# A change to a kernel

A Trainium2 kernel in Tile. Each change is traced through the code before it is run; then its result is given, and at the end why.

## The inputs

From the reference program:

~~~python
D_MODEL = 1024
BATCH = 1
SEQ = 512
DEPTH = 1
DEC_BATCH = 1
DEC_SEQ = 64
PAST_LEN = 512
CHUNK = 64
D_A = D_MODEL
D_B = D_MODEL
CONV_A_WIDTH = 3
CONV_B_WIDTH = 31
D_FF = 2816
D_IN = 3 * D_A + 2 * D_B + 2 * D_MODEL
EPS = 1e-6
kernel_name = "hybrid_streaming_conv_encoder_step"
_drawn_inputs = setup_inputs
def setup_inputs(seed: int = 0) -> dict:
    key = jax.random.key(seed)
    k = jax.random.split(key, 24)
    f32 = jnp.float32
    def nrm(kk, shape, scale):
        return jax.random.normal(kk, shape, f32) * scale
    def gain(kk, shape):
        return 1.0 + 0.02 * jax.random.normal(kk, shape, f32)
    L = DEPTH
    return {
        "x_prompt": nrm(k[0], (BATCH, SEQ, D_MODEL), 1.0),
        "x_sample": nrm(k[1], (DEC_BATCH, DEC_SEQ, D_MODEL), 1.0),
        "cache_conv_a": nrm(k[2], (L, DEC_BATCH, CONV_A_WIDTH - 1, D_A), 1.0),
        "cache_conv_b": nrm(k[3], (L, DEC_BATCH, CONV_B_WIDTH - 1, D_B), 1.0),
        "ffn1_norm": gain(k[4], (L, D_MODEL)),
        "ffn1_w_gate_up": nrm(k[5], (L, D_MODEL, 2 * D_FF), D_MODEL ** -0.5),
        "ffn1_w_down": nrm(k[6], (L, D_FF, D_MODEL), D_FF ** -0.5),
        "mix_norm": gain(k[7], (L, D_MODEL)),
        "w_in": nrm(k[8], (L, D_MODEL, D_IN), D_MODEL ** -0.5),
        "conv_a_w": nrm(k[9], (L, CONV_A_WIDTH, D_A), CONV_A_WIDTH ** -0.5),
        "conv_b_w": nrm(k[10], (L, CONV_B_WIDTH, D_B), CONV_B_WIDTH ** -0.5),
        "conv_b_bias": nrm(k[11], (L, D_B), 0.02),
        "conv_b_ln_g": gain(k[12], (L, D_B)),
        "conv_b_ln_b": nrm(k[13], (L, D_B), 0.02),
        "w_a_out": nrm(k[14], (L, D_A, D_MODEL), D_A ** -0.5),
        "w_b_out": nrm(k[15], (L, D_B, D_MODEL), D_B ** -0.5),
        "w_out": nrm(k[16], (L, D_MODEL, D_MODEL), D_MODEL ** -0.5),
        "ffn2_norm": gain(k[17], (L, D_MODEL)),
        "ffn2_w_gate_up": nrm(k[18], (L, D_MODEL, 2 * D_FF), D_MODEL ** -0.5),
        "ffn2_w_down": nrm(k[19], (L, D_FF, D_MODEL), D_FF ** -0.5),
        "final_norm": gain(k[20], (D_MODEL,)),
    }
def setup_inputs(seed=0):
    import zlib
    import numpy as np
    out = dict(_drawn_inputs(seed))
    spreads = {}
    factors = {'ffn1_norm': 4.79,
     'conv_b_bias': 5.01,
     'conv_b_ln_g': 46.387,
     'conv_b_ln_b': 45.075,
     'ffn2_norm': 8.0,
     'final_norm': 8.704,
     'cache_conv_a': 5.662}
    for name, (base, spread) in spreads.items():
        noise = np.random.default_rng([zlib.crc32(name.encode()), seed]).standard_normal(out[name].shape)
        drawn = base * np.exp(spread * noise) if base else spread * noise
        out[name] = __import__('jax').numpy.asarray(drawn.astype(out[name].dtype))
    for name, factor in factors.items():
        out[name] = (out[name] * factor).astype(out[name].dtype)
    return out
~~~

## The kernel

This version passes the check below.

~~~python
from contextlib import ExitStack
import concourse.bass as bass
import concourse.tile as tile
from concourse import mybir
from concourse._compat import with_exitstack
F32 = mybir.dt.float32
F32R = mybir.dt.float32r
I32 = mybir.dt.int32
AF = mybir.ActivationFunctionType
ALU = mybir.AluOpType
P = 128
D = 1024
KT = D // P
DFF = 2816
FT = DFF // P
SEQ = 512
DSEQ = 64
T = SEQ + DSEQ
H = T // 2
EPS = 1e-6
WA, WB = 3, 31
HA, HB = WA - 1, WB - 1
LA = HA + SEQ + HA + DSEQ
LB = HB + SEQ + HB + DSEQ
R_N1, R_NM, R_N2, R_NF = 0, 1, 2, 3
R_CA = 4
R_CB = R_CA + WA
R_BIAS = R_CB + WB
R_LG, R_LB = R_BIAS + 1, R_BIAS + 2
R_HA = R_LB + 1
R_HB = R_HA + HA
NPAR = R_HB + HB
NHIST = 2 * HB + 2 * HA
GROUPS = (range(0, FT // 2), range(FT // 2, FT))
LATE = range(5, KT)
HALVES = ((0, H), (H, T))
LATE_SPANS = (((0, 320),), ((320, T),))
FIRST_KS = (1, 3, 4)
WARM = 10
RS = 0.703952253
LN_AT = 4
POOL_TAPS = (4,) + 6 * (13,) + (9,)
class Ordered:
    def __init__(self, tc, engine):
        self.tc, self.engine = tc, engine
    def __getattr__(self, op):
        fn = getattr(self.engine, op)
        def call(*args, **kwargs):
            return self.tc.keep_in_program_order(fn(*args, **kwargs))
        return call
@with_exitstack
def tile_encoder_step(
    ctx: ExitStack,
    tc: tile.TileContext,
    x, params, ffn1_gu, ffn1_dn, w_in, w_a_out, w_b_out, w_out, ffn2_gu, ffn2_dn,
    y, hist,
):
    nc = tc.nc
    pe, dve, sca, pool = (
        Ordered(tc, e) for e in (nc.tensor, nc.vector, nc.scalar, nc.gpsimd)
    )
    cpool = ctx.enter_context(tc.tile_pool(name="cpool", bufs=1))
    wraw = ctx.enter_context(tc.tile_pool(name="wraw", bufs=3))
    wsp = ctx.enter_context(tc.tile_pool(name="wsp", bufs=3))
    act = ctx.enter_context(tc.tile_pool(name="act", bufs=38))
    conv = ctx.enter_context(tc.tile_pool(name="conv", bufs=KT))
    tmp = ctx.enter_context(tc.tile_pool(name="tmp", bufs=4))
    rpool = ctx.enter_context(tc.tile_pool(name="rpool", bufs=1))
    mmps = ctx.enter_context(tc.tile_pool(name="mmps", bufs=4, space=bass.MemoryType.PSUM))
    uid = [0]
    def nm(s):
        uid[0] += 1
        return f"{s}_{uid[0]}"
    def atile(dt=F32, n=T):
        return act.tile([P, 640], dt, tag="act", name=nm("act"))[:, :n]
    def wtile(tag, dt=F32, n=LB):
        return conv.tile([P, LB], dt, tag=tag, name=nm(tag), bufs=2)[:, :n]
    def ctile():
        return conv.tile([P, T], F32, tag="c", name=nm("c"))
    def ttile(dt=F32):
        return tmp.tile([P, T], dt, tag="tmp", name=nm("tmp"))
    def psum2():
        return mmps.tile([P, 2, 512], F32, tag="mm", name=nm("mm"))
    def halves(ap):
        return ap.rearrange("p (s n) -> p s n", s=2)
    def half(ap, s):
        return ap[:, s * H : (s + 1) * H]
    ones = cpool.tile([P, P], F32, tag="ones", name="ones")
    pool.memset(ones, 1.0)
    ones_r = cpool.tile([P, P], F32R, tag="ones_r", name="ones_r")
    eps = cpool.tile([P, 1], F32, tag="eps", name="eps")
    pool.memset(eps, EPS)
    prm_src = params.rearrange("p (r j) -> p r j", j=KT)
    gains = cpool.tile([P, R_CA, KT], F32, tag="gains", name="gains")
    sca.dma_start(gains, prm_src[:, :R_CA, :])
    prm = cpool.tile([P, NPAR - R_CA, KT], F32, tag="prm", name="prm")
    hst = cpool.tile([P, KT, NHIST], F32, tag="hst", name="hst")
    X = [cpool.tile([P, T], F32, tag=f"x{j}", name=f"x{j}") for j in range(KT)]
    def table(func):
        t = cpool.tile([P, 1], F32, tag="table", name=nm("table"))
        sca.activation(t, eps, func)
    sca.copy(ones_r, ones)
    warm = psum2()
    for _ in range(WARM):
        pe.matmul(warm[:, 0, :P], ones, ones, start=True, stop=True)
    def par(j, r, n=1):
        return gains[:, r : r + n, j] if r < R_CA else prm[:, r - R_CA : r - R_CA + n, j]
    class Stream:
        def __init__(self, ahead):
            self.src, self.ready, self.ahead, self.done = [], {}, ahead, 0
        def add(self, w, row0, k, col0, kept=False):
            ap = w[0, row0 : row0 + k * P, col0 : col0 + P].rearrange("(k p) n -> p k n", p=P)
            self.src.append((ap, k, kept))
            return len(self.src) - 1
        def prep(self, low=dve):
            n = self.done
            self.done += 1
            ap, k, kept = self.src[n]
            raw = wraw.tile([P, KT, P], F32, tag="raw", name=nm("raw"))[:, :k, :]
            nc.sync.dma_start(raw, ap)
            if kept:
                hi, lo = (
                    (atile(F32R, k * P) if kept is True else wtile(kept, F32R, k * P)).rearrange(
                        "p (k n) -> p k n", n=P
                    )
                    for _ in range(2)
                )
            else:
                hi, lo = (
                    wsp.tile([P, KT, P], F32R, tag=t, name=nm(t))[:, :k, :] for t in ("whi", "wlo")
                )
            sca.copy(hi, raw)
            low.tensor_tensor(lo, raw, hi.bitcast(F32), op=ALU.subtract)
            self.ready[n] = (hi, lo)
        def get(self, n):
            while self.done < min(len(self.src), n + 1 + self.ahead):
                self.prep()
            return self.ready.pop(n)
    ws = Stream(2)
    plan = {}
    def plan_tile(name, w, row0, ks, col0, kept=False):
        plan[name] = []
        for i, k in enumerate(ks):
            at = kept[i] if isinstance(kept, tuple) else kept
            plan[name].append(ws.add(w, row0, k, col0, kept=at))
            row0 += k * P
    FIRST = [("f1", "g", 0), ("f1", "u", 0), ("f1", "g", 1)]
    def gu_col(part, i):
        return i * P + (DFF if part == "u" else 0)
    def plan_ffn(f, gu, dn):
        for g, grp in enumerate(GROUPS):
            for i in grp:
                for part in "gu":
                    if (f, part, i) not in plan:
                        plan_tile((f, part, i), gu, 0, (KT,), gu_col(part, i))
            for j in range(KT):
                if f == "f2" and g == 1 and j in LATE:
                    ks, kept = (4, 4, 3), True if j < KT - 1 else ("w", "wp", "pt")
                else:
                    ks, kept = (6, 5), False
                plan_tile((f, "d", g, j), dn, grp[0] * P, ks, j * P, kept=kept)
    for name in FIRST:
        plan[name] = []
    row = 0
    for k in FIRST_KS:
        for name in FIRST:
            plan[name].append(ws.add(ffn1_gu, row, k, gu_col(*name[1:]), kept=True))
        row += k * P
    plan_ffn("f1", ffn1_gu, ffn1_dn)
    for j in range(KT):
        for b in (4, 3):
            plan_tile(("p", b, j), w_in, 0, (KT,), b * D + j * P)
    for j in range(KT):
        for b in (1, 2, 0):
            plan_tile(("p", b, j), w_in, 0, (KT,), b * D + j * P)
    for j in range(KT):
        plan_tile(("p", 5, j), w_in, 0, (KT,), 5 * D + j * P)
        plan_tile(("ya", j), w_a_out, 0, (KT,), j * P)
    for j in range(KT):
        plan_tile(("p", 6, j), w_in, 0, (KT,), 6 * D + j * P)
    for j in range(KT):
        plan_tile(("yb", j), w_b_out, 0, (KT,), j * P)
    for j in range(KT):
        plan_tile(("o", j), w_out, 0, (KT,), j * P)
    plan_ffn("f2", ffn2_gu, ffn2_dn)
    def mm(ps, w, kk, xs, first, last, spans=HALVES):
        (whi, wlo), (xh, xl) = w, xs
        for n, (a, b) in enumerate(((whi, xh), (whi, xl), (wlo, xh))):
            for s, (i, e) in enumerate(spans):
                pe.matmul(
                    ps[:, s, : e - i], a[:, kk, :], b[:, i:e],
                    start=first and n == 0, stop=last and n == 2,
                )
    def chunks(name):
        got = []
        for n in plan[name]:
            w = ws.get(n)
            got += [(w, kk) for kk in range(ws.src[n][1])]
        return got
    pool_taps, dve_taps = [], []
    portion = [0, 0, 0]
    def fill(n_dve, n_pool=0):
        for _ in range(min(n_pool, len(pool_taps))):
            if dve_taps and pool_taps[0][0] > dve_taps[0][0] + 1:
                break
            pool_taps.pop(0)[1]()
        for _ in range(min(n_dve, len(dve_taps))):
            if pool_taps and pool_taps[0][0] <= dve_taps[0][0]:
                break
            dve_taps.pop(0)[1]()
    early = {}
    def product(name, xs):
        if name in early:
            return early.pop(name)[:, :, :H]
        ps = psum2()
        fill(portion[0])
        k = 0
        for n in plan[name]:
            w = ws.get(n)
            for kk in range(ws.src[n][1]):
                mm(ps, w, kk, xs[k], k == 0, k == len(xs) - 1)
                k += 1
        fill(*portion[1:])
        return ps[:, :, :H]
    def high(v):
        hi = atile(F32R)
        sca.copy(hi, v)
        return hi
    def low(v, hi):
        lo = atile(F32R)
        dve.tensor_tensor(lo, v, hi.bitcast(F32), op=ALU.subtract)
        return lo
    def split(v):
        hi = high(v)
        return hi, low(v, hi)
    def split_scaled(v, g):
        hi, lo = atile(F32R), atile(F32R)
        sca.activation(hi, v, AF.Copy, scale=g)
        dve.scalar_tensor_tensor(lo, v, g, hi.bitcast(F32), op0=ALU.mult, op1=ALU.subtract)
        return hi, lo
    class Sum:
        def __init__(self):
            self.acc = rpool.tile([P, T], F32, tag="acc", name=nm("acc"), bufs=2)
            self.n, self.last, self.pending, self.terms = 0, None, [], None
        def square(self, v, by=sca, span=slice(0, T)):
            self.n += 1
            out = (self.acc if self.n == 1 else ttile())[:, span]
            if by is sca:
                by.activation(out, v[:, span], AF.Square)
            else:
                by.tensor_tensor(out, v[:, span], v[:, span], op=ALU.mult)
            if self.n == KT:
                self.last = out
            elif self.n > 1:
                self.pending.append((out, span))
        def add(self, e):
            if self.pending:
                v, span = self.pending.pop(0)
                e.tensor_tensor(self.acc[:, span], self.acc[:, span], v, op=ALU.add)
        def plain(self, v):
            self.n += 1
            if self.n == 1:
                pool.tensor_copy(self.acc, v)
            elif self.n < KT:
                pool.tensor_tensor(self.acc, self.acc, v, op=ALU.add)
            else:
                self.last = v
        def gather(self, span=slice(0, T)):
            acc, hi, lo = (v[:, span] for v in (self.acc, ttile(F32R), ttile(F32R)))
            dve.tensor_tensor(acc, acc, self.last, op=ALU.add)
            sca.copy(hi, acc)
            dve.tensor_tensor(lo, acc, hi.bitcast(F32), op=ALU.subtract)
            self.terms = [(ones_r, hi), (ones_r, lo)]
        def total(self, spans=HALVES):
            p = psum2()
            span = slice(spans[0][0], spans[-1][1])
            terms = self.terms or [(ones, self.acc[:, span]), (ones, self.last)]
            for s, (i, e) in enumerate(spans):
                for n, (one, v) in enumerate(terms):
                    pe.matmul(
                        p[:, s, : e - i], one, v[:, i - span.start : e - span.start],
                        start=n == 0, stop=n == 1,
                    )
            n = spans[0][1] - spans[0][0]
            return p[:, :, :n] if len(spans) == 2 else p[:, 0, :n]
    def rstd(total, spans=HALVES):
        a, t = ttile(), ttile()
        r = rpool.tile([P, T], F32, tag="r", name=nm("r"), bufs=2)
        tot = total.total(spans)
        span = slice(spans[0][0], spans[-1][1])
        dve.tensor_scalar(
            halves(a) if len(spans) == 2 else a[:, span], tot, 1.0 / D, EPS,
            op0=ALU.mult, op1=ALU.add,
        )
        each = [(r[:, i:e], a[:, i:e], t[:, i:e]) for i, e in spans]
        steps = (
            lambda y, a, t: dve.tensor_scalar(
                y.bitcast(I32), a.bitcast(I32), -0.5, 1595932665.0, op0=ALU.mult, op1=ALU.add
            ),
            lambda y, a, t: dve.scalar_tensor_tensor(
                t, y, -RS, y, op0=ALU.mult, op1=ALU.mult
            ),
            lambda y, a, t: dve.tensor_tensor(t, t, a, op=ALU.mult),
            lambda y, a, t: dve.scalar_tensor_tensor(
                y, t, 2.38924456 * RS, y, op0=ALU.add, op1=ALU.mult
            ),
            lambda y, a, t: dve.tensor_tensor(t, y, y, op=ALU.mult),
            lambda y, a, t: dve.tensor_tensor(a, t, a, op=ALU.mult),
            lambda y, a, t: dve.tensor_scalar(t, a, 0.375, -1.25, op0=ALU.mult, op1=ALU.add),
            lambda y, a, t: dve.tensor_tensor(t, t, a, op=ALU.mult),
            lambda y, a, t: dve.scalar_tensor_tensor(y, t, 1.875, y, op0=ALU.add, op1=ALU.mult),
        )
        for step in steps:
            for y, x, v in each:
                step(y, x, v)
        return r
    ss = Sum()
    xg = []
    def load(j):
        nc.sync.dma_start(X[j], x[j * P : (j + 1) * P, :])
    def begin(j):
        xg.append(split_scaled(X[j], par(j, R_N1)))
    def weights(lo=dve):
        for _ in FIRST:
            ws.prep(lo)
    def squares(*js):
        for j in js:
            ss.square(X[j], pool if j in (0, 2, 4) else sca)
    load(0)
    begin(0)
    squares(0)
    weights()
    load(1)
    begin(1)
    weights()
    load(2)
    load(3)
    begin(2)
    begin(3)
    squares(1, 2)
    weights(pool)
    for j in range(4, KT):
        load(j)
    ss.add(dve)
    ss.add(dve)
    squares(3)
    begin(4)
    begin(5)
    ss.add(dve)
    squares(5, 4)
    ss.add(dve)
    ss.add(dve)
    begin(6)
    begin(7)
    squares(6, 7)
    ss.add(dve)
    for _ in range(3):
        ws.prep(pool)
    nc.sync.dma_start(prm, prm_src[:, R_CA:, :])
    table(AF.Silu)
    first = {name: psum2() for name in FIRST}
    firstw = {}
    for name in FIRST:
        firstw[name] = []
        for n in plan[name]:
            w = ws.ready.pop(n)
            firstw[name] += [(w, kk) for kk in range(ws.src[n][1])]
    for k in range(KT):
        if k == KT - 1:
            R1 = rstd(ss)
        for name in FIRST:
            w, kk = firstw[name][k]
            mm(first[name], w, kk, xg[k], k == 0, k == KT - 1)
    early.update(first)
    def update(j, ps):
        dve.scalar_tensor_tensor(halves(X[j]), ps, 0.5, halves(X[j]), op0=ALU.mult, op1=ALU.add)
    def ffn(f, xg, sums, finish, R=None):
        for g, grp in enumerate(GROUPS):
            hs = []
            for i in grp:
                t = ttile()
                ps = product((f, "g", i), xg)
                if R is None:
                    R = rstd(sums)
                dve.tensor_tensor(halves(t), ps, halves(R), op=ALU.mult)
                sca.activation(t, t, AF.Silu)
                pool.tensor_tensor(t, t, R, op=ALU.mult)
                ps = product((f, "u", i), xg)
                dve.tensor_tensor(halves(t), ps, halves(t), op=ALU.mult)
                hs.append(split(t))
            if g == 0:
                for j in range(KT):
                    update(j, product((f, "d", g, j), hs))
            else:
                finish(hs)
    def finish1(hs):
        for j in range(KT):
            update(j, product(("f1", "d", 1, j), hs))
            nxg.append(split_scaled(X[j], par(j, R_NM)))
            nss.square(X[j])
            nss.add(pool)
    nss, nxg = Sum(), []
    ffn("f1", xg, ss, finish1, R1)
    ss, xg = nss, nxg
    ss.gather()
    def gated(name, xs, t, dst, h):
        ps = product(name, xs)
        for d0, s, n0, n in ((h, 0, 0, H), (h + H, 1, 0, SEQ - H), (2 * h + SEQ, 1, SEQ - H, DSEQ)):
            dve.tensor_tensor(
                dst[:, d0 : d0 + n], ps[:, s, n0 : n0 + n], t[:, s * H + n0 : s * H + n0 + n],
                op=ALU.mult,
            )
    def history(dst, h, j, r_h, col):
        pool.memset(dst[:, :h], 0.0)
        pool.tensor_copy(dst[:, h + SEQ : 2 * h + SEQ], par(j, r_h, h))
    def keep_history(src, h, length, j, col):
        pool.tensor_copy(hst[:, j, col : col + h], src[:, SEQ : SEQ + h])
        pool.tensor_copy(hst[:, j, col + h : col + 2 * h], src[:, length - h : length])
    lnsum = Sum()
    R = None
    C = []
    def taps_of(j, G):
        N = LB - HB
        w, n_pool = [], POOL_TAPS[j]
        def tap(k):
            gk, t = G[:, k : k + N], par(j, R_CB + k)
            n = k - n_pool
            if k == 0:
                w.append(wtile("wp", n=N))
                sca.activation(w[0], gk, AF.Identity, scale=t, bias=par(j, R_BIAS))
            elif n < 0:
                v = wtile("pt", n=N)
                sca.activation(v, gk, AF.Copy, scale=t)
                pool.tensor_tensor(w[0], w[0], v, op=ALU.add)
            elif n < 2:
                w.append(wtile("w", n=N))
                if n == 0:
                    dve.scalar_tensor_tensor(w[1], gk, t, w[0], op0=ALU.mult, op1=ALU.add)
                else:
                    dve.tensor_scalar(w[2], gk, t, None, op0=ALU.mult)
            else:
                v = w[1 + n % 2]
                dve.scalar_tensor_tensor(v, gk, t, v, op0=ALU.mult, op1=ALU.add)
        def total():
            c = ctile()
            for o, i, n in ((0, 0, SEQ), (SEQ, HB + SEQ, DSEQ)):
                dve.tensor_tensor(
                    c[:, o : o + n], w[1][:, i : i + n], w[2][:, i : i + n], op=ALU.add
                )
            lnsum.plain(c)
            C.append(c)
        for k in range(WB):
            (pool_taps if k < n_pool else dve_taps).append((j, lambda k=k: tap(k)))
        dve_taps.append((j, total))
    portion[:] = 1, 3, 3
    for j in range(KT):
        t = ttile()
        ps = product(("p", 4, j), xg)
        if R is None:
            R = rstd(ss)
        dve.tensor_tensor(halves(t), ps, halves(R), op=ALU.mult)
        sca.activation(t, t, AF.Sigmoid)
        pool.tensor_tensor(t, t, R, op=ALU.mult)
        G = atile(F32, LB)
        history(G, HB, j, R_HB, 0)
        gated(("p", 3, j), xg, t, G, HB)
        keep_history(G, HB, LB, j, 0)
        taps_of(j, G)
    R2 = rpool.tile([P, T], F32, tag="r2", name="r2")
    pool.tensor_tensor(R2, R, R, op=ALU.mult)
    AB = []
    for j in range(KT):
        portion[:] = 1, 2, 3
        t = ttile()
        ps = product(("p", 1, j), xg)
        dve.tensor_tensor(halves(t), ps, halves(R2), op=ALU.mult)
        G = atile(F32, LA)
        history(G, HA, j, R_HA, 2 * HB)
        portion[:] = 2, 2, 3
        gated(("p", 2, j), xg, t, G, HA)
        portion[:] = 1, 2, 3
        keep_history(G, HA, LA, j, 2 * HB)
        N = LA - HA
        w = atile(F32, N)
        sca.activation(w, G[:, 0:N], AF.Copy, scale=par(j, R_CA))
        for k in range(1, WA):
            dve.scalar_tensor_tensor(
                w, G[:, k : k + N], par(j, R_CA + k), w, op0=ALU.mult, op1=ALU.add
            )
        ps = product(("p", 0, j), xg)
        a = ttile()
        dve.tensor_tensor(halves(a), ps, halves(R), op=ALU.mult)
        for o, i, n in ((0, 0, SEQ), (SEQ, HA + SEQ, DSEQ)):
            dve.tensor_tensor(a[:, o : o + n], a[:, o : o + n], w[:, i : i + n], op=ALU.mult)
        AB.append(split(a))
    sca.dma_start(hist.rearrange("(j p) n -> p j n", p=P), hst)
    M, SGB, BA = [], [], []
    def center(j, mu):
        dve.tensor_tensor(C[j], C[j], mu, op=ALU.subtract)
        var.square(C[j])
        var.add(pool)
    def swish(i, RL, sig={}):
        if i < KT:
            dve.tensor_tensor(C[i], C[i], RL, op=ALU.mult)
            sig[i] = ttile()
            sca.activation(sig[i], C[i], AF.Sigmoid, scale=par(i, R_LG), bias=par(i, R_LB))
        j = i - 1
        if 0 <= j < KT:
            dve.tensor_scalar(
                C[j], C[j], par(j, R_LG), par(j, R_LB), op0=ALU.mult, op1=ALU.add
            )
            dve.tensor_tensor(sig[j], sig[j], C[j], op=ALU.mult)
            BA.append(high(sig[j]))
        j = i - 2
        if 0 <= j < KT:
            BA[j] = (BA[j], low(sig[j], BA[j]))
    portion[:] = 2, 3, 3
    for j in range(KT):
        if j == LN_AT:
            fill(len(dve_taps), len(pool_taps))
            lnsum.gather()
        if j == LN_AT + 3:
            RL = rstd(var)
            dve_taps += [(KT, lambda i=i: swish(i, RL)) for i in range(KT + 2)]
            portion[:] = 0, 1, 0
        t = ttile()
        ps = product(("p", 5, j), xg)
        dve.tensor_tensor(halves(t), ps, halves(R), op=ALU.mult)
        sca.activation(t, t, AF.Sigmoid)
        if j == LN_AT + 2:
            var.gather()
        if j == LN_AT:
            mu = ttile()
            sca.mul(halves(mu), lnsum.total(), 1.0 / D)
            var = Sum()
            dve_taps += [(KT, lambda i=i: center(i, mu)) for i in range(KT)]
            portion[:] = 0, 2, 0
        ps = product(("ya", j), AB)
        if j < KT - 2:
            m = atile()
        else:
            m = wtile("w", n=T)
        dve.tensor_tensor(halves(m), ps, halves(t), op=ALU.mult)
        M.append(m)
    for j in range(KT):
        sg = wtile(("wp", "pt")[j // 2], n=T) if j < 4 else ctile()
        ps = product(("p", 6, j), xg)
        dve.tensor_tensor(halves(sg), ps, halves(R), op=ALU.mult)
        sca.activation(sg, sg, AF.Sigmoid)
        SGB.append(sg)
    fill(len(dve_taps))
    MS = []
    for j in range(KT):
        ps = product(("yb", j), BA)
        dve.tensor_tensor(halves(SGB[j]), ps, halves(SGB[j]), op=ALU.mult)
        dve.tensor_tensor(M[j], M[j], SGB[j], op=ALU.add)
        MS.append(split(M[j]))
    ss = Sum()
    xg = []
    for j in range(KT):
        ps = product(("o", j), MS)
        dve.tensor_tensor(halves(X[j]), ps, halves(X[j]), op=ALU.add)
        xg.append(split_scaled(X[j], par(j, R_N2)))
        ss.square(X[j])
        ss.add(pool)
    ss.gather()
    def finish2(hs):
        fsum = Sum()
        for j in range(LATE[0]):
            update(j, product(("f2", "d", 1, j), hs))
            fsum.square(X[j])
            fsum.add(pool)
        late = {}
        ydst = y.rearrange("(q a p) t -> q p a t", a=2, p=P)
        def put(spans, engines, pieces, queues):
            i, e = spans[0]
            n = e - i
            ys = []
            for q in range(KT // 2):
                yt = atile(n=2 * n).rearrange("p (a n) -> p a n", a=2)
                for a in range(2):
                    sca.activation(
                        yt[:, a, :], X[2 * q + a][:, i:e], AF.Copy, scale=par(2 * q + a, R_NF)
                    )
                ys.append(yt)
            RF = rstd(fsum, spans)[:, i:e]
            for n, (q, a, size) in enumerate(pieces):
                for b in range(a, a + size):
                    engines[q].tensor_tensor(ys[q][:, b, :], ys[q][:, b, :], RF, op=ALU.mult)
                queues[n % 2].dma_start(ydst[q, :, a : a + size, i:e], ys[q][:, a : a + size, :])
        for spans in LATE_SPANS:
            i, e = spans[0]
            fsum.n = LATE[0]
            for j in LATE:
                if i == 0:
                    late[j] = chunks(("f2", "d", 1, j))
                ps = psum2()
                for k, (w, kk) in enumerate(late[j]):
                    mm(ps, w, kk, hs[k], k == 0, k == len(hs) - 1, spans)
                xj = X[j][:, i:e]
                dve.scalar_tensor_tensor(
                    xj, ps[:, 0, : e - i], 0.5, xj, op0=ALU.mult, op1=ALU.add
                )
                if i > 0 and j == LATE[0]:
                    put(
                        LATE_SPANS[0], 4 * (pool,), [(q, 0, 2) for q in range(4)],
                        (nc.sync, nc.sync),
                    )
                    fsum.terms = None
                fsum.square(X[j], span=slice(i, e))
                fsum.add(dve)
            if i == 0:
                fsum.gather(slice(i, e))
        put(
            spans, (dve, pool, dve, dve),
            ((0, 0, 1), (0, 1, 1), (1, 0, 2), (2, 0, 2), (3, 0, 1), (3, 1, 1)),
            (nc.sync, sca),
        )
    ffn("f2", xg, ss, finish2)
_WEIGHTS = [
    'ffn1_w_gate_up', 'ffn1_w_down', 'w_in', 'w_a_out', 'w_b_out', 'w_out', 'ffn2_w_gate_up',
    'ffn2_w_down',
]
def kernel(**inputs):
    import numpy as _np
    import concourse.bacc as _bacc
    import concourse.tile as _tile
    from concourse import mybir as _mybir
    from concourse.bass_utils import run_bass_kernel_spmd as _run
    def rows(name):
        return _np.asarray(inputs[name]).reshape(-1, D)
    x = _np.ascontiguousarray(_np.concatenate([rows('x_prompt'), rows('x_sample')]).T)
    params = _np.concatenate([rows(n) for n in (
        'ffn1_norm', 'mix_norm', 'ffn2_norm', 'final_norm', 'conv_a_w', 'conv_b_w', 'conv_b_bias',
        'conv_b_ln_g', 'conv_b_ln_b', 'cache_conv_a', 'cache_conv_b')])
    params = _np.ascontiguousarray(
        params.reshape(NPAR, KT, P).transpose(2, 0, 1)).reshape(P, NPAR * KT)
    nc = _bacc.Bacc("TRN2", target_bir_lowering=False, num_devices=1)
    arrays, args = {}, []
    given = {'x': x, 'params': params}
    given.update((n, _np.ascontiguousarray(inputs[n])) for n in _WEIGHTS)
    for name, a in given.items():
        arrays[f"in_{name}_dram"] = a
        args.append(nc.dram_tensor(f"in_{name}_dram", a.shape, _mybir.dt.from_np(a.dtype), kind="ExternalInput").ap())
    for name, shape in (("y", (D, T)), ("hist", (D, NHIST))):
        args.append(nc.dram_tensor(f"out_{name}_dram", shape, F32, kind="ExternalOutput").ap())
    with _tile.TileContext(nc) as tc:
        tile_encoder_step(tc, *args)
    r = _run(nc, [arrays], core_ids=[0]).results[0]
    y = _np.ascontiguousarray(r["out_y_dram"].T)
    hist = _np.ascontiguousarray(r["out_hist_dram"].T)[None, None]
    b, a = 2 * HB, 2 * HB + HA
    return (
        y[None, :SEQ], y[None, SEQ:],
        hist[:, :, b:a], hist[:, :, :HB], hist[:, :, a:], hist[:, :, HB:b],
    )
~~~

## The check

Each version is built for the chip and then run in the instruction-level simulator with its race detector on. The run must end, and the outputs must be finite and agree with the reference within bounds. A version can fail by a data race, a semaphore race, a deadlock, NaN or inf, wrong values, a read of memory that it has not written, or a refusal by the build. The simulator fills memory that was never written with NaN and refuses most reads of bytes that still belong to an earlier tile. Tile gives a tile its slot at its first write; tiles of one tag take their slots in the order in which the code first writes them, while other ready work may be reordered; a deadlock over slots is found when the kernel is built. The race detector takes semaphore waits and drains, with what follows from them, as order. Queue order serves between TensorE's matmuls and transposes, except in the row-tile case below; on another engine it does not order a compute instruction's write after an earlier compute instruction's read, whatever the distance. It also counts as data races, when nothing orders them, two engines on one PSUM bank and 32-partition quadrant, reads included; two matmuls from different row tiles of one tiling mode into one bank and quadrant; and two Pool instructions in which different Q7 cores both read or both write the same 16 partitions, the cores being counted from each operand's start partition. A wait on an engine's compute instruction covers its earlier compute instructions. Most reads of SBUF or PSUM bytes last written under another tensor's name are refused, padding included.

## Change 1, to the kernel above

~~~diff
--- before.py
+++ after.py
@@ -38,16 +38,32 @@
 FIRST_KS = (1, 3, 4)
 WARM = 10
 RS = 0.703952253
-LN_AT = 4
-POOL_TAPS = (4,) + 6 * (13,) + (9,)
+NS_COL, NS_LOAD = 1 / 2.4, 32 / 2.4
+NS_EL, NS_OP = 1 / 0.96, 70
+RAW_J = 3
+AHEAD = 1500
 class Ordered:
-    def __init__(self, tc, engine):
-        self.tc, self.engine = tc, engine
+    def __init__(self, tc, engine, cost=None):
+        self.tc, self.engine, self.cost, self.time = tc, engine, cost, 0.0
     def __getattr__(self, op):
         fn = getattr(self.engine, op)
         def call(*args, **kwargs):
+            if self.cost is not None:
+                self.time += self.cost(op, args[0], args[-1])
             return self.tc.keep_in_program_order(fn(*args, **kwargs))
         return call
+def columns(ap):
+    n = 1
+    for size in ap.shape[1:]:
+        n *= size
+    return n
+def dve_cost(op, out, _):
+    n = columns(out)
+    if op == "tensor_scalar":
+        return n * NS_EL / 2 + 2 * NS_OP
+    return n * NS_EL + NS_OP * (2 if op == "scalar_tensor_tensor" else 1)
+def pe_cost(op, _, moving):
+    return columns(moving) * NS_COL + NS_LOAD
 @with_exitstack
 def tile_encoder_step(
     ctx: ExitStack,
@@ -57,14 +73,17 @@
 ):
     nc = tc.nc
     pe, dve, sca, pool = (
-        Ordered(tc, e) for e in (nc.tensor, nc.vector, nc.scalar, nc.gpsimd)
+        Ordered(tc, e, c)
+        for e, c in (
+            (nc.tensor, pe_cost), (nc.vector, dve_cost), (nc.scalar, None), (nc.gpsimd, None)
+        )
     )
     cpool = ctx.enter_context(tc.tile_pool(name="cpool", bufs=1))
     wraw = ctx.enter_context(tc.tile_pool(name="wraw", bufs=3))
     wsp = ctx.enter_context(tc.tile_pool(name="wsp", bufs=3))
-    act = ctx.enter_context(tc.tile_pool(name="act", bufs=38))
+    act = ctx.enter_context(tc.tile_pool(name="act", bufs=45))
     conv = ctx.enter_context(tc.tile_pool(name="conv", bufs=KT))
-    tmp = ctx.enter_context(tc.tile_pool(name="tmp", bufs=4))
+    tmp = ctx.enter_context(tc.tile_pool(name="tmp", bufs=5))
     rpool = ctx.enter_context(tc.tile_pool(name="rpool", bufs=1))
     mmps = ctx.enter_context(tc.tile_pool(name="mmps", bufs=4, space=bass.MemoryType.PSUM))
     uid = [0]
@@ -74,9 +93,8 @@
     def atile(dt=F32, n=T):
         return act.tile([P, 640], dt, tag="act", name=nm("act"))[:, :n]
     def wtile(tag, dt=F32, n=LB):
-        return conv.tile([P, LB], dt, tag=tag, name=nm(tag), bufs=2)[:, :n]
-    def ctile():
-        return conv.tile([P, T], F32, tag="c", name=nm("c"))
+        bufs = 4 if tag == "w" else 2
+        return conv.tile([P, LB], dt, tag=tag, name=nm(tag), bufs=bufs)[:, :n]
     def ttile(dt=F32):
         return tmp.tile([P, T], dt, tag="tmp", name=nm("tmp"))
     def psum2():
@@ -155,7 +173,7 @@
                         plan_tile((f, part, i), gu, 0, (KT,), gu_col(part, i))
             for j in range(KT):
                 if f == "f2" and g == 1 and j in LATE:
-                    ks, kept = (4, 4, 3), True if j < KT - 1 else ("w", "wp", "pt")
+                    ks, kept = (4, 4, 3), True if j < KT - 1 else ("w", "w", "m")
                 else:
                     ks, kept = (6, 5), False
                 plan_tile((f, "d", g, j), dn, grp[0] * P, ks, j * P, kept=kept)
@@ -197,31 +215,33 @@
             w = ws.get(n)
             got += [(w, kk) for kk in range(ws.src[n][1])]
         return got
-    pool_taps, dve_taps = [], []
-    portion = [0, 0, 0]
-    def fill(n_dve, n_pool=0):
-        for _ in range(min(n_pool, len(pool_taps))):
-            if dve_taps and pool_taps[0][0] > dve_taps[0][0] + 1:
-                break
-            pool_taps.pop(0)[1]()
-        for _ in range(min(n_dve, len(dve_taps))):
-            if pool_taps and pool_taps[0][0] <= dve_taps[0][0]:
-                break
-            dve_taps.pop(0)[1]()
+    work = []
+    behind = []
+    def fill():
+        while work and dve.time < pe.time - AHEAD:
+            work.pop(0)()
+    def take():
+        while behind:
+            ready, then = behind.pop(0)
+            dve.time = max(dve.time, ready)
+            then()
     early = {}
-    def product(name, xs):
+    def product(name, xs, then=None):
         if name in early:
             return early.pop(name)[:, :, :H]
         ps = psum2()
-        fill(portion[0])
         k = 0
         for n in plan[name]:
             w = ws.get(n)
             for kk in range(ws.src[n][1]):
                 mm(ps, w, kk, xs[k], k == 0, k == len(xs) - 1)
                 k += 1
-        fill(*portion[1:])
-        return ps[:, :, :H]
+        take()
+        if then is None:
+            dve.time = max(dve.time, pe.time)
+            return ps[:, :, :H]
+        fill()
+        behind.append((pe.time, lambda: then(ps[:, :, :H])))
     def high(v):
         hi = atile(F32R)
         sca.copy(hi, v)
@@ -260,9 +280,9 @@
         def plain(self, v):
             self.n += 1
             if self.n == 1:
-                pool.tensor_copy(self.acc, v)
+                dve.tensor_copy(self.acc, v)
             elif self.n < KT:
-                pool.tensor_tensor(self.acc, self.acc, v, op=ALU.add)
+                dve.tensor_tensor(self.acc, self.acc, v, op=ALU.add)
             else:
                 self.last = v
         def gather(self, span=slice(0, T)):
@@ -403,102 +423,121 @@
     ffn("f1", xg, ss, finish1, R1)
     ss, xg = nss, nxg
     ss.gather()
-    def gated(name, xs, t, dst, h):
-        ps = product(name, xs)
+    def gate(ps, t, dst, h):
         for d0, s, n0, n in ((h, 0, 0, H), (h + H, 1, 0, SEQ - H), (2 * h + SEQ, 1, SEQ - H, DSEQ)):
             dve.tensor_tensor(
                 dst[:, d0 : d0 + n], ps[:, s, n0 : n0 + n], t[:, s * H + n0 : s * H + n0 + n],
                 op=ALU.mult,
             )
-    def history(dst, h, j, r_h, col):
+    def history(dst, h, j, r_h):
         pool.memset(dst[:, :h], 0.0)
         pool.tensor_copy(dst[:, h + SEQ : 2 * h + SEQ], par(j, r_h, h))
     def keep_history(src, h, length, j, col):
         pool.tensor_copy(hst[:, j, col : col + h], src[:, SEQ : SEQ + h])
         pool.tensor_copy(hst[:, j, col + h : col + 2 * h], src[:, length - h : length])
+    STRETCHES = lambda h: ((0, 0, SEQ), (SEQ, h + SEQ, DSEQ))
     lnsum = Sum()
-    R = None
     C = []
     def taps_of(j, G):
         N = LB - HB
-        w, n_pool = [], POOL_TAPS[j]
+        w = []
+        def first():
+            w.extend(wtile("w", n=N) for _ in range(2))
+            sca.activation(
+                w[0], G[:, :N], AF.Identity, scale=par(j, R_CB), bias=par(j, R_BIAS)
+            )
+            sca.activation(w[1], G[:, 1 : 1 + N], AF.Copy, scale=par(j, R_CB + 1))
         def tap(k):
-            gk, t = G[:, k : k + N], par(j, R_CB + k)
-            n = k - n_pool
-            if k == 0:
-                w.append(wtile("wp", n=N))
-                sca.activation(w[0], gk, AF.Identity, scale=t, bias=par(j, R_BIAS))
-            elif n < 0:
-                v = wtile("pt", n=N)
-                sca.activation(v, gk, AF.Copy, scale=t)
-                pool.tensor_tensor(w[0], w[0], v, op=ALU.add)
-            elif n < 2:
-                w.append(wtile("w", n=N))
-                if n == 0:
-                    dve.scalar_tensor_tensor(w[1], gk, t, w[0], op0=ALU.mult, op1=ALU.add)
-                else:
-                    dve.tensor_scalar(w[2], gk, t, None, op0=ALU.mult)
+            v = w[k % 2]
+            dve.scalar_tensor_tensor(
+                v, G[:, k : k + N], par(j, R_CB + k), v, op0=ALU.mult, op1=ALU.add
+            )
+        def total():
+            c = G[:, :T]
+            for o, i, n in STRETCHES(HB):
+                dve.tensor_tensor(
+                    c[:, o : o + n], w[0][:, i : i + n], w[1][:, i : i + n], op=ALU.add
+                )
+            C.append(c)
+        work.insert(max(0, len(work) - 6), first)
+        work.extend((lambda k=k: tap(k)) for k in range(2, WB))
+        work.append(total)
+        work.append(lambda: lnsum.plain(C[j]))
+    def scaled(j, R):
+        s = ttile()
+        dve.scalar_tensor_tensor(s, X[j], par(j, R_NM), R, op0=ALU.mult, op1=ALU.mult)
+        return split(s)
+    R = None
+    xn = []
+    gates = {}
+    def gate_b(j, raw):
+        def then(ps):
+            t = gates[j] = ttile()
+            if raw:
+                dve.tensor_tensor(halves(t), ps, halves(R), op=ALU.mult)
+                sca.activation(t, t, AF.Sigmoid)
+                dve.tensor_tensor(t, t, R, op=ALU.mult)
             else:
-                v = w[1 + n % 2]
-                dve.scalar_tensor_tensor(v, gk, t, v, op0=ALU.mult, op1=ALU.add)
-        def total():
-            c = ctile()
-            for o, i, n in ((0, 0, SEQ), (SEQ, HB + SEQ, DSEQ)):
-                dve.tensor_tensor(
-                    c[:, o : o + n], w[1][:, i : i + n], w[2][:, i : i + n], op=ALU.add
-                )
-            lnsum.plain(c)
-            C.append(c)
-        for k in range(WB):
-            (pool_taps if k < n_pool else dve_taps).append((j, lambda k=k: tap(k)))
-        dve_taps.append((j, total))
-    portion[:] = 1, 3, 3
-    for j in range(KT):
-        t = ttile()
-        ps = product(("p", 4, j), xg)
+                sca.activation(halves(t), ps, AF.Sigmoid)
+        return then
+    def value_b(j):
+        G = atile(F32, LB)
+        history(G, HB, j, R_HB)
+        def then(ps):
+            gate(ps, gates.pop(j), G, HB)
+            keep_history(G, HB, LB, j, 0)
+            taps_of(j, G)
+        return then
+    for j in range(KT):
+        raw = j < RAW_J
+        xs = xg if raw else xn
+        product(("p", 4, j), xs, gate_b(j, raw))
         if R is None:
             R = rstd(ss)
-        dve.tensor_tensor(halves(t), ps, halves(R), op=ALU.mult)
-        sca.activation(t, t, AF.Sigmoid)
-        pool.tensor_tensor(t, t, R, op=ALU.mult)
-        G = atile(F32, LB)
-        history(G, HB, j, R_HB, 0)
-        gated(("p", 3, j), xg, t, G, HB)
-        keep_history(G, HB, LB, j, 0)
-        taps_of(j, G)
-    R2 = rpool.tile([P, T], F32, tag="r2", name="r2")
-    pool.tensor_tensor(R2, R, R, op=ALU.mult)
+        if raw:
+            for i in range(KT * j // RAW_J, KT * (j + 1) // RAW_J):
+                xn.append(scaled(i, R))
+        product(("p", 3, j), xs, value_b(j))
+    xg = xn
     AB = []
-    for j in range(KT):
-        portion[:] = 1, 2, 3
-        t = ttile()
-        ps = product(("p", 1, j), xg)
-        dve.tensor_tensor(halves(t), ps, halves(R2), op=ALU.mult)
+    def c_of(j):
+        def then(ps):
+            t = gates[j] = ttile()
+            sca.copy(halves(t), ps)
+        return then
+    def cv_of(j):
         G = atile(F32, LA)
-        history(G, HA, j, R_HA, 2 * HB)
-        portion[:] = 2, 2, 3
-        gated(("p", 2, j), xg, t, G, HA)
-        portion[:] = 1, 2, 3
-        keep_history(G, HA, LA, j, 2 * HB)
-        N = LA - HA
-        w = atile(F32, N)
-        sca.activation(w, G[:, 0:N], AF.Copy, scale=par(j, R_CA))
-        for k in range(1, WA):
-            dve.scalar_tensor_tensor(
-                w, G[:, k : k + N], par(j, R_CA + k), w, op0=ALU.mult, op1=ALU.add
-            )
-        ps = product(("p", 0, j), xg)
-        a = ttile()
-        dve.tensor_tensor(halves(a), ps, halves(R), op=ALU.mult)
-        for o, i, n in ((0, 0, SEQ), (SEQ, HA + SEQ, DSEQ)):
-            dve.tensor_tensor(a[:, o : o + n], a[:, o : o + n], w[:, i : i + n], op=ALU.mult)
-        AB.append(split(a))
-    sca.dma_start(hist.rearrange("(j p) n -> p j n", p=P), hst)
+        history(G, HA, j, R_HA)
+        def then(ps):
+            gate(ps, gates.pop(j), G, HA)
+            keep_history(G, HA, LA, j, 2 * HB)
+            N = LA - HA
+            w = gates[j] = atile(F32, N)
+            sca.activation(w, G[:, 0:N], AF.Copy, scale=par(j, R_CA))
+            for k in range(1, WA):
+                dve.scalar_tensor_tensor(
+                    w, G[:, k : k + N], par(j, R_CA + k), w, op0=ALU.mult, op1=ALU.add
+                )
+        return then
+    def b_of(j):
+        def then(ps):
+            w, a = gates.pop(j), ttile()
+            for d0, s, n0, n, i in (
+                (0, 0, 0, H, 0), (H, 1, 0, SEQ - H, H), (SEQ, 1, SEQ - H, DSEQ, HA + SEQ)
+            ):
+                dve.tensor_tensor(
+                    a[:, d0 : d0 + n], ps[:, s, n0 : n0 + n], w[:, i : i + n], op=ALU.mult
+                )
+            AB.append(split(a))
+        return then
+    for j in range(KT):
+        for b, of in ((1, c_of), (2, cv_of), (0, b_of)):
+            product(("p", b, j), xg, of(j))
     M, SGB, BA = [], [], []
     def center(j, mu):
         dve.tensor_tensor(C[j], C[j], mu, op=ALU.subtract)
         var.square(C[j])
-        var.add(pool)
+        var.add(dve)
     def swish(i, RL, sig={}):
         if i < KT:
             dve.tensor_tensor(C[i], C[i], RL, op=ALU.mult)
@@ -514,41 +553,61 @@
         j = i - 2
         if 0 <= j < KT:
             BA[j] = (BA[j], low(sig[j], BA[j]))
-    portion[:] = 2, 3, 3
-    for j in range(KT):
-        if j == LN_AT:
-            fill(len(dve_taps), len(pool_taps))
+    def ga_of(j):
+        def then(ps):
+            t = gates[j] = ttile()
+            sca.activation(halves(t), ps, AF.Sigmoid)
+        return then
+    def ya_of(j):
+        def then(ps):
+            m = atile() if j < 4 else wtile("m" if j < 6 else "w", n=T)
+            dve.tensor_tensor(halves(m), ps, halves(gates.pop(j)), op=ALU.mult)
+            M.append(m)
+        return then
+    stage = [0]
+    def advance():
+        nonlocal var, mu, RL
+        if stage[0] == 0 and len(C) == KT and not work:
             lnsum.gather()
-        if j == LN_AT + 3:
-            RL = rstd(var)
-            dve_taps += [(KT, lambda i=i: swish(i, RL)) for i in range(KT + 2)]
-            portion[:] = 0, 1, 0
-        t = ttile()
-        ps = product(("p", 5, j), xg)
-        dve.tensor_tensor(halves(t), ps, halves(R), op=ALU.mult)
-        sca.activation(t, t, AF.Sigmoid)
-        if j == LN_AT + 2:
-            var.gather()
-        if j == LN_AT:
+        elif stage[0] == 1:
             mu = ttile()
             sca.mul(halves(mu), lnsum.total(), 1.0 / D)
             var = Sum()
-            dve_taps += [(KT, lambda i=i: center(i, mu)) for i in range(KT)]
-            portion[:] = 0, 2, 0
-        ps = product(("ya", j), AB)
-        if j < KT - 2:
-            m = atile()
+            work.extend((lambda i=i: center(i, mu)) for i in range(KT))
+        elif stage[0] == 2 and not work:
+            var.gather()
+        elif stage[0] == 3:
+            RL = rstd(var)
         else:
-            m = wtile("w", n=T)
-        dve.tensor_tensor(halves(m), ps, halves(t), op=ALU.mult)
-        M.append(m)
-    for j in range(KT):
-        sg = wtile(("wp", "pt")[j // 2], n=T) if j < 4 else ctile()
-        ps = product(("p", 6, j), xg)
-        dve.tensor_tensor(halves(sg), ps, halves(R), op=ALU.mult)
-        sca.activation(sg, sg, AF.Sigmoid)
-        SGB.append(sg)
-    fill(len(dve_taps))
+            return
+        stage[0] += 1
+    var = mu = RL = None
+    for j in range(KT):
+        if j == 5:
+            while len(C) < KT:
+                work.pop(0)()
+        product(("p", 5, j), xg, ga_of(j))
+        advance()
+        product(("ya", j), AB, ya_of(j))
+        advance()
+    take()
+    sca.dma_start(hist.rearrange("(j p) n -> p j n", p=P), hst)
+    while stage[0] < 4:
+        while work:
+            work.pop(0)()
+        advance()
+    work.extend((lambda i=i: swish(i, RL)) for i in range(KT + 2))
+    def gb_of(j):
+        sg = wtile("w", n=T) if j < 2 else atile()
+        def then(ps):
+            sca.activation(halves(sg), ps, AF.Sigmoid)
+            SGB.append(sg)
+        return then
+    for j in range(KT):
+        product(("p", 6, j), xg, gb_of(j))
+    while work:
+        work.pop(0)()
+    take()
     MS = []
     for j in range(KT):
         ps = product(("yb", j), BA)
~~~

### Trace

1. Inventory, in diff order.
 - Constants: `LN_AT`, `POOL_TAPS` go; cost constants arrive. `Ordered` keeps a build-time clock; `columns`, `dve_cost`, `pe_cost` read shapes only.
 - Pools: `act` 38→45, `tmp` 4→5, tag `c` gone, tag `w` 2→4, tags `wp`/`pt` gone, tag `m` (2) new, `r2` gone.
 - Late kept weights for j=7 go to `("w", "w", "m")`.
 - `fill`/`product`: PSUM evacuation is deferred through `behind` to the end of the next product.
 - `plain` moves to DVE.
 - Conv B: two accumulators, all taps on ACT/DVE, result written over `G[:, :T]`. `xn` is a normalized split.
 - Conv A and the p5, ya and p6 stages become callbacks; `advance` runs the layer norm by stages.

2. Space, in bytes per partition, each tile padded to 32.
 - cpool: 512+512+32+128+2208+2048+18432+32 = 23904.
 - wraw 12288, wsp 24576, act 45·2560 = 115200.
 - conv (4+2)·2560 = 15360, tmp 5·2304 = 11520, rpool 4·2304 = 9216.
 - Total 212064. The Trainium skill gives about 208 KiB usable, 212992. The earlier version came to 212576, so this one is smaller by 512.

3. Names and clocks. `cost(op, args[0], args[-1])`: matmul passes `ps, a, b` positionally, so the moving operand is last. DVE calls pass the output first and the last argument is ignored. `nonlocal var, mu, RL` binds to `var = mu = RL = None` in the enclosing function, which runs before any `advance()`. No use of `ctile`, `portion`, `dve_taps` or `R2` survives in the changed stages.

4. Is `R` set before a callback uses it? `product(("p", 4, 0), ...)` finds `behind` empty and appends. `R = rstd(ss)` follows. `gate_b(0)` runs in the `take()` of p3 j=0. `xn` receives i=0,1, then 2..4, then 5..7, so it holds eight pairs before j=3 reads it. For raw j the gate is sigmoid(ps·R)·R, and for the others it is sigmoid(ps) on normalized input; both agree with the value multiplied in `gate`.

5. Are list operands complete? ya j=0 reads `AB`; `b_of(7)` runs in the `take()` of p5 j=0, so eight entries exist. yb reads `BA` after `while work` drains ten `swish` steps, and `SGB` after the final `take()`. The hist DMA follows a `take()`, and all `keep_history` calls ran earlier.

6. Indices in `b_of`: w[0:288] with bank half 0; w[288:512] with half 1 columns 0..223; w[514:578] with half 1 columns 224..287. Length LA-HA = 578, in range. G for conv B is written at 0..29, 30..317, 318..541, 542..571 and 572..635, so 636 columns have no hole.

7. Tag `w`, 4 slots. `first` for channel j+1 is inserted six items before the end of the list, while channel j holds two slots: four live. For j+2 the insertion lies among j+1's last six items, behind j's `total`, so j's pair is released by earlier code. If the list is short, the index is 0 and at most channel j's tail follows. `first` always precedes its own taps. M6 and M7 take two slots after `while len(C) < KT` has drained every tap and total; sg0 and sg1 take the other two. Later, j=7's four kept tiles find these released, since yb's `split` reads come earlier.

8. Could `act` deadlock at 45 slots?
 - p4/p3 at j=2: 16 raw + 16 xn + 3 G = 35; the raw ones leave after p3 j=2.
 - Conv A at j=7: 16 xn + 8 G + 16 AB + G_a + w = 42. `b_of(j)` runs before `G(j+1)` is made.
 - ya: 16+8+16+4 M = 44.
 - p6: AB is gone after ya 7. 16 xn + 8 C + 4 M + 6 SGB = 34. Each swish adds two BA and releases one C, and the high part comes one step before its low part, so the peak is about 43.
 - f2: 16+22 = 38; the late part 22 hs + 12 kept + 8 yt = 42.
 Every count stays within 45.

9. `tmp`, 5 slots. `scaled` holds one, and a gate another. Center holds mu, one square and a ga gate. `var.gather` holds hi, lo and a gate: 3. In `rstd`, hi and lo are read by matmuls issued before `a` is written, so their release does not depend on later code. Swish holds sig i, i-1 and i-2: three.

10. PSUM: four tiles of two banks. Deferred evacuation leaves one pending tile, one current, and at most one `total`, so the fourth slot remains spare. Does the next product's PE work need an evacuation emitted after it? No: with four slots it waits at most for an earlier tile, whose evacuation was emitted earlier.

11. Overwriting G in place is the riskiest access: DVE taps read G, then `total` writes `c[:, o : o + n]` into it on DVE. The Trainium skill says of VectorE that the pipeline DRAIN does not make a same-engine read-after-write safe, and by the check queue order does not order a compute write after an earlier compute read, so queue order alone is not enough. `total` reads `w[0]` (last written by tap 30) and `w[1]` (tap 29). That dependency makes it wait on tap 30's completion, which covers the earlier reads. ACT's `first` feeds the same chain, and Pool's `keep_history` read is a tracked cross-engine dependency on the same tile. The center step then writes C after `mu`, which depends on every `plain` read.

12. Operand legality: each PSUM read has one PSUM input (`gate`, `b_of`, `ya_of`) or is an ACT read. Pool touches only SBUF, on aligned 128 partitions. `dve.tensor_copy(self.acc, v)` is SBUF to SBUF.

13. Stages cannot stall: the drain loop after ya empties `work` and advances 0→4. If `plain(C[7])` is still queued at j=5, stage 0 is held by `not work` until it runs.

14. Weighing: no certain fault was met. Tight counts are tag `w` at 4 of 4, act at 44 of 45 and SBUF with about 800 bytes spare. The riskiest new access is the write over G, closed by `w[0][:, i : i + n], w[1][:, i : i + n]` being inputs of that write. The forecast is a pass, with slot deadlock as the leading remaining risk.

Verdict before the run: it passes the check (chance of passing: 79 in 100).

### Result

The version passed the check. It also gave the right result on a Trainium2 chip.

## Why change 1 passed

A near version deadlocked:

~~~text
DeadlockException: Deadlock detected!
Tile w_502_4716 (needed by I-4718, InstActivation from kernel.py::53) is waiting for a slot of tag 'w' of pool 'conv' (bufs=4); all of that tag's slots are held by w_460_4422, w_461_4423, w_481_4566, w_482_4567.
Tile raw_524_4931 (needed by I-4932, InstDMACopy from kernel.py::140) is waiting for a slot of tag 'raw' of pool 'wraw' (bufs=3); all of that tag's slots are held by raw_506_4729, raw_511_4793, raw_518_4866.
If the tiles on a line above must be live at the same time, raise bufs= for their tag or give some of them another tag.
  line 702, in kernel: with _tile.TileContext(nc) as tc:
~~~

From that version to this one (the hunks that bear on the fault; 6 others are left out):

~~~diff
--- before.py
+++ after.py
@@ -443,9 +441,11 @@
     def taps_of(j, G):
         N = LB - HB
-        w = [wtile("w", n=N) for _ in range(2)]
-        sca.activation(
-            w[0], G[:, :N], AF.Identity, scale=par(j, R_CB), bias=par(j, R_BIAS)
-        )
-        sca.activation(w[1], G[:, 1 : 1 + N], AF.Copy, scale=par(j, R_CB + 1))
+        w = []
+        def first():
+            w.extend(wtile("w", n=N) for _ in range(2))
+            sca.activation(
+                w[0], G[:, :N], AF.Identity, scale=par(j, R_CB), bias=par(j, R_BIAS)
+            )
+            sca.activation(w[1], G[:, 1 : 1 + N], AF.Copy, scale=par(j, R_CB + 1))
         def tap(k):
             v = w[k % 2]
@@ -460,4 +460,5 @@
                 )
             C.append(c)
+        work.insert(max(0, len(work) - 6), first)
         work.extend((lambda k=k: tap(k)) for k in range(2, WB))
         work.append(total)
~~~

The likeliest break is tag `w`, with `bufs=4`, shared by successive conv B channels. In the near version, `taps_of` wrote both accumulators as soon as it was called. The message shows a third pair's first write, `w_502_4716` by activation I-4718, waiting while two earlier pairs, `w_460_4422`, `w_461_4423` and `w_481_4566`, `w_482_4567`, hold all four slots. The oldest pair is freed only by its `total`, still queued in `work` and so emitted later.

Engine order likely closes the cycle. Behind the blocked activation sit ACT's `sca.copy(hi, raw)` copies, which fits the full `raw` slots in the message. DVE work placed ahead of the remaining taps needs those copies.

This version defers both first writes in `first` and places it by `work.insert(max(0, len(work) - 6), first)`. At that point `work` ends with taps 27 to 30, `total` and `plain` of the previous channel, so the `total` of the channel before that is emitted earlier. Only the previous pair and the new one are then live, four in all. The rule, that a tile gets its slot at its first write and one tag's tiles are first written in code order, comes from the check; the slot counts come from the message and code. The pass covers the simulator, and the chip run was separately right.

The trace in hindsight. Step 7 decided it: it puts `first` behind the `total` of the channel two back. Step 8 holds four false counts. "16 xn + 8 G + 16 AB + G_a + w = 42": at j=7 `AB` holds 14 tiles while `G_a` and `w` live, so 40. "16 xn + 8 C + 4 M + 6 SGB = 34" and "the peak is about 43": the last p6 matmuls read xn before the callbacks of `gb_of(6)` and `gb_of(7)` write, so the first has 4 SGB, 32, and while xn lives there are at most 16 xn + 16 BA + 4 M + 4 SGB, 40. "22 hs + 12 kept + 8 yt = 42": the first four yt are written after the last matmuls of j=5, which leaves 22 hs + 6 kept + 4 yt, and the other four after the last read of hs, so the late part peaks at 22 hs + 12 kept, 34. All stay under 45, and ya's 44 stands. Step 2's 212064 bytes recounts. Step 11 leans on unprinted dependency tracking for `keep_history`. The run settles the doubt over slots.

To carry over. When per-channel work is deferred through a queue, check where each tile's first write lands in the emitted code: the last access of the tile that holds its slot must stand earlier, or the builder may report a slot deadlock.
